# A change to a kernel

A Trainium2 kernel in raw Bass for eight cores. Each change is traced through the code before it is run; then its result is given, and at the end why.

## The inputs

From the reference program:

~~~python
D_MODEL = 2048
BATCH = 4
SEQ = 2048
DEPTH = 1
D_MIX = D_MODEL
D_RET = D_MIX // 2
D_S5 = D_MIX - D_RET
RET_HEADS = 4
RET_HEAD_DIM = D_RET // RET_HEADS
RET_CHUNK = 128
S5_GROUP = 16
S5_GROUPS = D_S5 // S5_GROUP
S5_STATE = 64
S5_DT_MIN = 0.001
S5_DT_MAX = 0.1
D_FF = -(-8 * D_MODEL // (3 * 256)) * 256
N_PROJ = 4 * D_RET + D_S5
ROPE_BASE = 10000.0
EPS = 1e-6
def setup_inputs(seed: int = 0) -> dict:
    key = jax.random.key(seed)
    ks = jax.random.split(key, 24)
    f32 = jnp.float32
    def nrm(k, shape, scale):
        return jax.random.normal(k, shape, f32) * scale
    n_idx = jnp.arange(S5_STATE, dtype=f32)
    x = nrm(ks[0], (BATCH, SEQ, D_MODEL), 1.0)
    c = nrm(ks[1], (BATCH, D_MODEL), 1.0)
    w_ada = nrm(ks[2], (DEPTH, D_MODEL, 6 * D_MODEL), D_MODEL ** -0.5)
    b_ada = nrm(ks[3], (DEPTH, 6 * D_MODEL), 0.01)
    norm1_w = 1.0 + nrm(ks[4], (DEPTH, D_MODEL), 0.02)
    w_in = nrm(ks[5], (DEPTH, D_MODEL, N_PROJ), D_MODEL ** -0.5)
    ret_norm_w = 1.0 + nrm(ks[6], (DEPTH, D_RET), 0.02)
    s5_a_re = -0.5 + nrm(ks[7], (DEPTH, S5_GROUPS, S5_STATE), 0.01)
    s5_a_im = math.pi * n_idx + nrm(ks[8], (DEPTH, S5_GROUPS, S5_STATE), 0.01)
    s5_log_step = jax.random.uniform(ks[9], (DEPTH, S5_GROUPS), f32,
                                     math.log(S5_DT_MIN), math.log(S5_DT_MAX))
    s5_b_re = nrm(ks[10], (DEPTH, S5_GROUPS, S5_STATE, S5_GROUP), (2 * S5_GROUP) ** -0.5)
    s5_b_im = nrm(ks[11], (DEPTH, S5_GROUPS, S5_STATE, S5_GROUP), (2 * S5_GROUP) ** -0.5)
    s5_c_re = nrm(ks[12], (DEPTH, S5_GROUPS, S5_GROUP, S5_STATE), 0.5)
    s5_c_im = nrm(ks[13], (DEPTH, S5_GROUPS, S5_GROUP, S5_STATE), 0.5)
    s5_d = nrm(ks[14], (DEPTH, S5_GROUPS, S5_GROUP), 1.0)
    w_glu = nrm(ks[15], (DEPTH, D_S5, D_S5), D_S5 ** -0.5)
    b_glu = nrm(ks[16], (DEPTH, D_S5), 0.01)
    w_out = nrm(ks[17], (DEPTH, D_MIX, D_MODEL), D_MIX ** -0.5)
    norm2_w = 1.0 + nrm(ks[18], (DEPTH, D_MODEL), 0.02)
    w_gate_up = nrm(ks[19], (DEPTH, D_MODEL, 2 * D_FF), D_MODEL ** -0.5)
    w_down = nrm(ks[20], (DEPTH, D_FF, D_MODEL), D_FF ** -0.5)
    final_norm_w = 1.0 + nrm(ks[21], (D_MODEL,), 0.02)
    return {'x': x, 'c': c, 'w_ada': w_ada, 'b_ada': b_ada, 'norm1_w': norm1_w,
            'w_in': w_in, 'ret_norm_w': ret_norm_w,
            's5_a_re': s5_a_re, 's5_a_im': s5_a_im, 's5_log_step': s5_log_step,
            's5_b_re': s5_b_re, 's5_b_im': s5_b_im, 's5_c_re': s5_c_re, 's5_c_im': s5_c_im,
            's5_d': s5_d, 'w_glu': w_glu, 'b_glu': b_glu, 'w_out': w_out,
            'norm2_w': norm2_w, 'w_gate_up': w_gate_up, 'w_down': w_down,
            'final_norm_w': final_norm_w}
~~~

## The kernel

This version passes the check below. Parts that the changes do not touch are left out, as marked.

~~~python
import collections
import numpy as np
import concourse.bass as bass
import concourse.mybir as mybir
from concourse.bass_utils import run_bass_kernel_spmd
F32 = mybir.dt.float32
BF16 = mybir.dt.bfloat16
AF = mybir.ActivationFunctionType
ALU = mybir.AluOpType
AX = mybir.AxisListType
D = 2048
NT = 1024
# ... lines 13 to 19 left out
RING = [("A", a) for a in range(8)] + [
    ("U", 0), ("A", 8), ("KV", 0), ("A", 9), ("KV", 1), ("A", 10), ("U", 1), ("A", 11), ("KV", 2), ("A", 12), ("KV", 3), ("A", 13),
    ("QK", 0), ("A", 14), ("VG", 0), ("A", 15), ("GLU", 0), ("A", 16), ("QK", 1), ("A", 17), ("VG", 1), ("A", 18),
    ("QK", 2), ("A", 19), ("VG", 2), ("A", 20), ("QK", 3), ("A", 21), ("VG", 3), ("A", 22), ("A", 23),
    ("WO", 0), ("WO", 1), ("WO", 2), ("WO", 3)]
SLOT = {tile: q for q, tile in enumerate(RING)}
class Names:
    pass
def declare(nc):
# ... lines 29 to 31 left out
    d.xm = din("xm", [NT, D]); d.xp = din("xp", [NP, D])
    d.pmask = din("pmask", [128, 1]); d.cT = din("cT", [128, 16])
    d.w_ada = din("w_ada", [24, 128, 8192]); d.b_ada = din("b_ada", [1, 6 * D]); d.b_adaT = din("b_adaT", [128, 96])
    d.n1w = din("n1w", [128, 16]); d.n2w = din("n2w", [128, 16]); d.fnw = din("fnw", [1, D])
# ... lines 36 to 44 left out
    d.ident = din("ident", [128, 128]); d.tri = din("tri", [128, 128])
# ... lines 46 to 50 left out
    d.out = nc.dram_tensor("out", [NT, D], F32, kind="ExternalOutput").ap()
# ... lines 52 to 55 left out
class Map:
    def __init__(self, nc, base):
        self.nc, self.at = nc, base
    def __call__(self, name, shape, dt=F32):
        n = int(np.prod(shape[1:])) * (2 if dt == BF16 else 4)
        off = self.at
        self.at = off + -(-n // 32) * 32
        assert self.at <= 229344, (name, self.at)
        return self.nc.alloc_sbuf_tensor_at(name, list(shape), dt, offset=off)
def place(nc):
    t = Names()
    m = Map(nc, 16512)
    t.identb = m("identb", [128, 128], BF16)
    t.a2 = m("a2", [128, 16]); t.sh2 = m("sh2", [128, 16])
    t.ssq = m("ssq", [128, 16]); t.rstd = m("rstd", [128, 16])
# ... lines 71 to 79 left out
    t.cT = m("cT_sb", [128, 16]); t.condb = m("condb", [128, 16], BF16)
# ... lines 81 to 83 left out
    t.crep = m("crep", [128, 16, 128], BF16)
    zone = m.at
    t.hp = m("hp", [128, 16, NP], BF16); t.hm = m("hm", [128, 16, NT], BF16)
    ring = m.at
    t.ring = [m(f"ring{i}", [128, 8192], BF16) for i in range(3)]
# ... lines 89 to 94 left out
    m = Map(nc, x)
    t.xs = [m(f"xs{i}", [128, D]) for i in range(2)]; t.xn = [m(f"xn{i}", [128, D], BF16) for i in range(2)]
    t.junk = m("junk", [128, D], BF16)
    assert m.at <= y
    m = Map(nc, y)
    t.Are, t.Aim, t.dtt, t.ar, t.ph, t.cre, t.cim, t.tA, t.tB, t.tC, t.tD = [m("s5_" + n, [128, 32]) for n in "Are Aim dtt ar ph cre cim tA tB tC tD".split()]
    t.E = m("s5_E", [128, 17, 32])
    vb = m.at
    t.eA, t.eF, t.mag, t.PWre, t.PWim = [m("s5_" + n, [128, 17, 32]) for n in "eA eF mag PWre PWim".split()]
    t.Bre, t.Bim, t.Cre, t.Cim, t.Crn, t.bbre, t.bbim, t.tE = [m("s5_" + n, [128, 32, 16]) for n in "Bre Bim Cre Cim Crn bbre bbim tE".split()]
    t.pb = [m(f"pb{i}", [128, 4, 9, 16]) for i in range(2)]
    t.Bst = [m(f"Bst{r}", [128, 4, 8, 16], BF16) for r in range(2)]
    t.CLb = [[m(f"CLb{r}{i}", [128, 4, 9, 16], BF16) for r in range(2)] for i in range(2)]
# ... lines 108 to 113 stand in the diff
    t.ssmg = m("ssmg", [128, 8, NT], BF16); t.stateb = m("stateb", [128, 4, 512], BF16)
    heads = m.at
    t.iota = m("iota_sb", [128, 256])
    t.cosp = [m(f"cosp{i}", [128, 128]) for i in range(2)]; t.sinp = [m(f"sinp{i}", [128, 128]) for i in range(2)]
    t.cosC = [m(f"cosC{i}", [128, 256]) for i in range(3)]; t.sinC = [m(f"sinC{i}", [128, 256]) for i in range(3)]
    t.frac = m("frac", [128, 256]); t.fabs = m("fabs", [128, 256]); t.prod = m("prod", [128, 256]); t.turn = m("turn", [128, 256])
    t.m1 = m("m1", [128, 2, 256]); t.m2 = m("m2", [128, 2, 256]); t.w = m("w_s5", [128, 2, 256]); t.r = m("r_s5", [128, 2, 256])
    t.m3 = m("m3", [128, 2, 128]); t.m4 = m("m4", [128, 2, 128])
    t.sp = [m(f"sprev{i}", [128, 2, 128], BF16) for i in range(2)]
# ... lines 123 to 126 left out
    m = Map(nc, y)
    t.mixT = m("mixT", [128, 8, NT], BF16)
    m = Map(nc, heads)
    t.g1bc = m("g1bc", [128, D]); t.g2bc = m("g2bc", [128, D])
# ... lines 131 to 134 left out
    m = Map(nc, x)
# ... lines 136 to 139 left out
    m = Map(nc, zone)
# ... lines 141 to 145 left out
    m = Map(nc, zone)
    t.xres = m("xres", [128, 8, D])
    place_ffn(nc, t, fixb, ring, x, y, heads)
    t.b = [nc.alloc_psum_tensor(f"bank{i}", [128, 512], F32) for i in range(8)]
    return t
def place_ffn(nc, t, fixb, ring, x, y, heads):
    wo = [ring + 16384 * (SLOT["WO", i] % 3) for i in range(3)]
    tail = Map(nc, heads + 16384)
    t.h2T = [tail(f"h2T{i}", [128, NT], BF16) for i in range(12)]
    crep = Map(nc, t.crep_at)
    t.h2T += [crep(f"h2T{i}", [128, NT], BF16) for i in range(12, 14)]
    m = Map(nc, wo[1])
# ... lines 158 to 160 left out
    m = Map(nc, wo[0])
    t.wgu += [m(f"wgu{i}", [128, 2, 16, 128], BF16) for i in range(1, 3)]
    m = Map(nc, wo[2])
    t.act = [m(f"act{i}", [128, NT], BF16) for i in range(8)]
    m = Map(nc, heads)
    t.act += [m(f"act{i}", [128, NT], BF16) for i in range(8, 12)]
    m = Map(nc, x + 16384)
    t.dw = [m(f"dw{i}", [128, 512]) for i in range(2)]
    t.xn2 = [m(f"xn2_{i}", [128, D], BF16) for i in range(2)]
    assert m.at <= y
    m = Map(nc, x + 18432)
    t.sgb = [m(f"sgb{i}", [128, 512], BF16) for i in range(2)]
    t.act += [m(f"act{i}", [128, NT], BF16) for i in range(12, 16)]
    m = Map(nc, y + 18432)
    t.act.append(m("act16", [128, NT], BF16))
    assert m.at <= heads
    m = Map(nc, fixb)
    t.act.append(m("act17", [128, NT], BF16))
    assert m.at <= t.crep_at
    wd = [Map(nc, x), Map(nc, y)]
    t.wd = [m(f"wd{i}", [128, 18, 512], BF16) for i, m in enumerate(wd)]
    wl = [Map(nc, x), Map(nc, y)]
    t.wl = [wl[i % 2](f"wl{i}", [128, 8, 512], BF16) for i in range(4)]
    m = Map(nc, heads + 16384)
    t.fnw = m("fnw_sb", [128, D]); t.ob = [m(f"ob{i}", [128, D]) for i in range(2)]
    m = Map(nc, y + 16384)
    t.junk2 = m("junk2", [128, D], BF16)
    m = Map(nc, t.crep_at)
# ... lines 189 to 195 stand in the diff
    "pe_qk rot rot_out pe_vg vg pe_sc scv sca pe_out gst gmv gsr grs yn rtok pe_rt mix "
    "pe_glu sgl ms "
    "pe_wo wm xo n2_sq n2_sr n2_rs n2_xn n2_tr n2_h n2_hv mod2 "
    "pe_gu sl act dmul pe_dn xd fsq fsr frs fob"
).split()
class Sems(collections.namedtuple("Sems", SEM_NAMES)):
    pass
def semaphores(nc):
    s = Sems(*[nc.alloc_semaphore(n) for n in SEM_NAMES])
    def slots(name, k):
        return [nc.alloc_semaphore(f"{name}{i}") for i in range(k)]
    s.d_ring = slots("d_ring", 3); s.d_xs = slots("d_xs", 3); s.d_st = slots("d_st", 2); s.d_mat = slots("d_mat", 2)
# ... lines 208 to 219 left out
def consumed(s, q):
    kind, i = RING[q]
    if kind == "A":
        return s.pe_ada, i + 1
    if kind == "U":
# ... lines 225 to 234 left out
def landed(e, s, kind, i):
    q = SLOT[kind, i]
    e.wait_ge(s.d_ring[q % 3], 16 * (q // 3 + 1))
    return q % 3
def run(kind, first, n):
    return [(kind, first + i) for i in range(n)]
PROJ = (run("U", 0, 16) + run("A", 8, 1) + run("KV", 0, 8) + run("A", 9, 1) + run("KV", 8, 8) + run("A", 10, 1)
        + run("U", 16, 16) + run("A", 11, 1) + run("KV", 16, 8) + run("A", 12, 1) + run("KV", 24, 8) + run("A", 13, 1)
        + run("QK", 0, 8) + run("A", 14, 1) + run("VG", 0, 8) + run("A", 15, 1) + run("GLU", 0, 16) + run("A", 16, 1)
        + run("QK", 8, 8) + run("A", 17, 1) + run("VG", 8, 8) + run("A", 18, 1) + run("QK", 16, 8) + run("A", 19, 1)
        + run("VG", 16, 8) + run("A", 20, 1) + run("QK", 24, 8) + run("A", 21, 1) + run("VG", 24, 8) + run("A", 22, 2)
# ... lines 246 to 248 left out
def proj_free(e, s, r):
# ... lines 250 to 252 left out
    if kind == "U":
        e.wait_ge(s.u, i + 1)
    elif kind == "KV":
        e.wait_ge(s.vp, i + 1)
        e.wait_ge(s.krot, 2 * i + 2)
    elif kind == "QK":
        e.wait_ge(s.rot, 2 * i + 2)
    elif kind == "VG":
        e.wait_ge(s.vg, 2 * i + 2)
    elif kind == "GLU":
        e.wait_ge(s.sgl, i + 1)
    elif kind == "A":
        e.wait_ge(s.ada, i + 1)
    else:
        e.wait_ge(s.wm, i + 1)
# ... lines 268 to 274 stand in the diff
            return half, r - base
    return None, None
PIECES = [(b, 128 * b, min(512, 1024 - 128 * b)) for b in range(8)] + [(b, 128 * b + 512, 512 - 128 * b) for b in range(4)]
POFF = [sum(1024 - 128 * x for x in range(b)) for b in range(8)]
def ffn_tile(i):
    part = 0
    while i >= 4 * PARTS[part] + 32:
        i -= 4 * PARTS[part] + 32
        part += 1
    return part, i
def ffn_index(part, j):
    return sum(4 * n + 32 for n in PARTS[:part]) + j
def down_tile(part, q):
    return (q // 4, q % 4) if part == 2 else (q % 8, q // 8)
def strided(x):
    return x.rearrange("(c i) f -> i c f", i=8)
def sp_program(nc, d, t, s):
    e = nc.sync
    e.dma_start(out=t.cT[:], in_=d.cT[:]).then_inc(s.d_c, 16)
    def tokens(i):
# ... lines 295 to 301 stand in the diff
    tokens(1); tokens(2)
# ... lines 303 to 311 stand in the diff
        i = cc % 2
        e.wait_ge(s.clb, 2 * cc + 2)
        for r in range(2):
            e.dma_start(out=d.cls[cc, :, r, :].rearrange("p (a b) -> p a b", a=4), in_=t.CLb[i][r][:, :, 0:8, :].rearrange("p a e c -> p a (e c)")).then_inc(s.d_st[i], 16)
# ... lines 316 to 325 stand in the diff
        if cc >= 2:
            e.wait_ge(s.pe_y, 4 * (cc - 1))
        else:
            e.wait_ge(s.tz, 2)
        e.dma_start(out=t.w1[i][:], in_=d.w1s[cc].rearrange("p (a r n) -> p a r n", a=4, r=2)).then_inc(s.d_mat[i], 16)
        e.dma_start(out=t.cl[i][:], in_=d.cls[cc].rearrange("p r (a b) -> p r a b", a=4)).then_inc(s.d_mat[i], 16)
        for k in range(8):
            e.dma_start(out=t.T[i][16 * k:16 * k + 16, :, 0:(k + 1) * 16], in_=d.ks[cc, :, :, (7 - k) * 16:128]).then_inc(s.d_mat[i], 16)
    def rotary(n):
# ... lines 335 to 356 left out
    for x, seg, sem in ((t.g1bc, 2, s.d_g1), (t.g2bc, 5, s.d_g2)):
        e.dma_start(out=x[:], in_=d.b_ada[0:1, seg * D:(seg + 1) * D].partition_broadcast(128)).then_inc(sem, 16)
# ... lines 359 to 361 left out
    for tt in (0, 1, 2, 4, 5, 6, 7, 3):
# ... lines 363 to 368 left out
        e.dma_start(out=t.xres[:, tt, :], in_=strided(d.xm)[tt]).then_inc(s.d_xres[tt], 16)
# ... lines 370 to 376 left out
def pool_program(nc, d, t, s):
    e = nc.gpsimd
    src = {"A": d.w_ada, "U": d.w_u, "KV": d.w_kv, "QK": d.w_qk, "VG": d.w_vg, "WO": d.w_out}
    def load(q):
        if q >= 3:
            sem, n = consumed(s, q - 3)
            e.wait_ge(sem, n)
        kind, i = RING[q]
        if kind == "A":
            seg, cg = ADA[i]
            w = d.w_ada[seg * 4 + cg]
# ... lines 388 to 398 stand in the diff
    e.wait_ge(s.p_dve, P_PW)
    pb = Chain(e, s.pbk)
    def c_powers(cc):
        k = slice(4 * cc, 4 * cc + 4)
        def C(x):
            return x[:, k, :].unsqueeze(2).to_broadcast([128, 4, 9, 16])
        def W(x):
            return x[:, 8:17, k].rearrange("p e k -> p k e").unsqueeze(3).to_broadcast([128, 4, 9, 16])
        x, y = t.pb
        if cc >= 2:
            e.wait_ge(s.pe_prep, 3 * (cc - 2) + 3)
            e.wait_ge(s.d_st[cc % 2], 64 * (cc // 2))
        if cc:
            e.wait_ge(s.clb, 2 * cc)
        pb(e.tensor_tensor(x[:], C(t.Cre), W(t.PWre), op=ALU.mult))
        pb(e.tensor_tensor(y[:], C(t.Cim), W(t.PWim), op=ALU.mult)); pb.sync()
        e.tensor_tensor(t.CLb[cc % 2][0][:], x[:], y[:], op=ALU.subtract).then_inc(s.clb, 1)
        e.wait_ge(s.clb, 2 * cc + 1)
# ... lines 417 to 435 stand in the diff
            e.wait_ge(s.pe_st, n - 2)
        e.tensor_tensor(t.kp[n % 3][:, 0, :], t.ra[:, 0, :], t.rb[:, 1, :], op=ALU.subtract).then_inc(s.kp, 1)
        e.tensor_tensor(t.kp[n % 3][:, 1, :], t.ra[:, 1, :], t.rb[:, 0, :], op=ALU.add).then_inc(s.kp, 1)
    def previous_states(k):
        e.wait_ge(s.m34, 2 * k + 2)
        if k >= 2:
            e.wait_ge(s.pe_y, k - 1)
        e.tensor_tensor(t.sp[k % 2][:, 0, :], t.m3[:, 0, :], t.m4[:, 1, :], op=ALU.subtract).then_inc(s.sprev, 1)
        e.tensor_tensor(t.sp[k % 2][:, 1, :], t.m3[:, 1, :], t.m4[:, 0, :], op=ALU.add).then_inc(s.sprev, 1)
# ... lines 445 to 457 left out
        half, n = s5_slot(r)
# ... lines 459 to 464 left out
        half, n = s5_slot(r)
# ... lines 466 to 475 left out
    for r in range(MAIN):
# ... lines 477 to 481 left out
        if kind == "U" and i % 16 == 15 or kind == "KV" and i % 8 == 7:
            load(q); load(q + 1)
# ... lines 484 to 510 left out
    for i in range(3):
        load(q); load(q + 1)
        q += 2
    for h in range(1, 4):
# ... lines 515 to 517 left out
        load(q); load(q + 1); load(q + 2); load(q + 3)
        q += 4
    gate(3)
    while q < len(RING):
        load(q)
# ... lines 523 to 552 left out
def pe_program(nc, d, t, s):
# ... lines 554 to 556 left out
    def ada(r, a):
        bank = r % 3 if a >= 8 else a % 2
        if a >= 8:
            proj_free(e, s, r)
        elif a >= 2:
            e.wait_ge(s.ada, a - 1)
        w = t.ring[landed(e, s, "A", a)]
        for kc in range(16):
            ins = e.matmul(t.b[bank][:], t.crep[:, kc, :], w[:, kc * 512:(kc + 1) * 512], start=(kc == 0), stop=(kc == 15))
        ins.then_inc(s.pe_ada, 1)
    def normed(i):
        e.wait_ge(s.n1_xn, i + 1)
# ... lines 569 to 575 stand in the diff
    def s5_matrices(cc):
        def free(q):
            if q >= 2:
                e.wait_ge(s.prep, q - 1)
        e.wait_ge(s.bst, 2 * cc + 2)
        q = 3 * cc
        free(q)
        for pair in range(4):
            for r in range(2):
                k = pair * 2 + r
                ins = e.transpose(bank_bf(t, 6 + q % 2)[:, k * 128:(k + 1) * 128], t.Bst[r][:, pair].rearrange("p a b -> p (a b)"), t.identb[:])
        ins.then_inc(s.pe_prep, 1)
        e.wait_ge(s.clb, 2 * cc + 2)
        e.wait_ge(s.d_Dd, 16)
        for half in range(2):
            q = 3 * cc + 1 + half
            free(q)
            rows = slice(64 * half, 64 * half + 64)
            for pair in range(4):
                g = 8 * cc + 2 * pair + half
                for r in range(2):
                    ins = e.matmul(t.b[6 + q % 2][0:16, pair * 128:(pair + 1) * 128], t.Bst[r][rows, pair, 0, :],
                                   t.CLb[cc % 2][r][rows, pair, 1:9, :].rearrange("p a b -> p (a b)"), start=(r == 0), stop=(r == 1))
                    if r == 0:
                        e.matmul(t.b[6 + q % 2][0:16, pair * 128 + 112:(pair + 1) * 128], t.identb[0:16, 0:16], t.Dd[:, g * 16:(g + 1) * 16], start=False, stop=False)
# ... lines 601 to 611 stand in the diff
        w = t.ring[landed(e, s, "U", cg)] if j == 0 and blk == 0 else t.ring[SLOT["U", cg] % 3]
        x = t.hm if blk else t.hp
        proj_free(e, s, r)
        if r < 2:
            e.wait_ge(s.ada, 7 + r)
        for kc in range(16):
            if r == 0:
                e.wait_ge(s.modp, kc + 1)
            elif r == 8:
                e.wait_ge(s.modm, kc + 1)
            ins = e.matmul(t.b[r % 3][:], x[:, kc, j::8] if blk else x[:, kc, j * 128:(j + 1) * 128], w[:, kc * 512:(kc + 1) * 512], start=(kc == 0), stop=(kc == 15))
        ins.then_inc(s.pe_u, 1)
    def kv_tile(r, n):
        h, tt = divmod(n, 8)
        w = t.ring[landed(e, s, "KV", h) if tt == 0 else SLOT["KV", h] % 3]
        proj_free(e, s, r)
        for kc in range(16):
            ins = e.matmul(t.b[r % 3][:], t.hp[:, kc, tt * 128:(tt + 1) * 128], w[:, kc * 512:(kc + 1) * 512], start=(kc == 0), stop=(kc == 15))
# ... lines 630 to 634 left out
            e.wait_ge(s.st, n // 8)
        if n == 0:
            e.wait_ge(s.prep, 24)
        for dc in range(2):
            ins = e.matmul(t.b[7][:, dc * 256:(dc + 1) * 256], t.kp[n % 3][:, dc, :], t.vp[n % 3][:], start=(n % 8 == 0 and dc == 0), stop=(n % 8 == 7), skip_group_check=True)
        ins.then_inc(s.pe_st, 1)
    def u_blocks(k):
        if k % 16 == 0:
            e.wait_ge(s.u, 16 * (k // 16 + 1))
# ... lines 644 to 650 stand in the diff
                ins = e.transpose(bank_bf(t, 4)[:, (2 * g + blk) * 128:(2 * g + blk + 1) * 128], t.utok[:, blk, l + g, :], t.identb[:])
        ins.then_inc(s.pe_trp, 1)
    def s_block(k):
        cc = k // 4
        if k % 4 == 0:
            e.wait_ge(s.d_mat[cc % 2], 160 * (cc // 2 + 1))
        e.wait_ge(s.ub, k + 1)
        if k:
            e.wait_ge(s.m12, 2 * k)
# ... lines 660 to 663 left out
    def outputs(k):
        cc = k // 4
# ... lines 666 to 668 left out
        elif k % 4 == 0:
# ... lines 670 to 677 left out
    def to_features(cc, half):
# ... lines 679 to 682 left out
        for i in range(4 * half, 4 * half + 4):
            ins = e.transpose(bank_bf(t, 4)[:, (4 + i % 4) * 128:(5 + i % 4) * 128], t.gy[:, 7 - i, :, :].rearrange("p g c -> p (g c)"), t.identb[:])
        ins.then_inc(s.pe_ft, 1)
    def s5_before(r):
        half, n = s5_slot(r)
# ... lines 688 to 692 left out
        if 0 <= n < 16:
            if n == 0 and half:
                e.wait_ge(s.ft, 8)
            elif n >= 8 and n % 4 < 2:
# ... lines 697 to 699 left out
        half, n = s5_slot(r)
# ... lines 701 to 707 left out
    for r in range(MAIN):
        kind, i = PROJ[r]
        s5_before(r)
        if kind == "U":
            u_tile(r, i)
            if i in (16, 17):
                kv_state(i - 2)
        elif kind == "KV":
            kv_tile(r, i)
            if i % 16 >= 2:
                kv_state(i - 2)
# ... lines 719 to 724 stand in the diff
        h, p = divmod(j, 8)
        w = t.ring[landed(e, s, "QK", h) if p == 0 else SLOT["QK", h] % 3]
        g, half = (p % 4) // 2, p % 2
        col = (p // 4) * 256 + half * 128
        proj_free(e, s, r)
        for kc in range(16):
            ins = e.matmul(t.b[r % 3][:], w[:, kc * 512 + col:kc * 512 + col + 128], t.hm[:, kc, g * 512:(g + 1) * 512], start=(kc == 0), stop=(kc == 15))
        ins.then_inc(s.pe_qk, 1)
    def vg_tile(r, j):
        h, tt = divmod(j, 8)
        w = t.ring[landed(e, s, "VG", h) if tt == 0 else SLOT["VG", h] % 3]
        proj_free(e, s, r)
        for kc in range(16):
            ins = e.matmul(t.b[r % 3][:], t.hm[:, kc, tt * 128:(tt + 1) * 128], w[:, kc * 512:(kc + 1) * 512], start=(kc == 0), stop=(kc == 15))
# ... lines 739 to 758 left out
    def retention(h):
        e.wait_ge(s.vg, 16 * h + 16)
        e.wait_ge(s.st, h + 1)
        for a in range(8):
# ... lines 763 to 766 left out
            elif i >= 4 and i % 2 == 0:
# ... lines 768 to 778 left out
    def ret_transpose(h, half):
# ... lines 780 to 782 left out
        for dc in range(2):
            for i in range(4):
                ins = e.transpose(bank_bf(t, 3)[:, (dc * 4 + i) * 128:(dc * 4 + i + 1) * 128], t.rtok[4 * half + i][:, dc * 128:(dc + 1) * 128], t.identb[:])
        ins.then_inc(s.pe_rt, 1)
        done.rt += 1
    def glu(r0):
        w = t.ring[landed(e, s, "GLU", 0)]
# ... lines 790 to 797 left out
    for h in range(4):
# ... lines 799 to 807 left out
        ada(r, (14, 17, 19, 21)[h])
# ... lines 809 to 816 left out
        ada(r, (15, 18, 20, 22)[h])
        r += 1
        if h == 3:
            ada(r, 23)
            r += 1
        scores(h)
        if h == 0:
            glu(r)
            r += 16
            ada(r, 16)
            r += 1
    def wo_part(w, kcs):
        p, tt, cg = w // 16, (w % 16) // 2, w % 2 + 2 * (w // 16)
        wt = t.ring[landed(e, s, "WO", cg) if tt == 0 else SLOT["WO", cg] % 3]
        for kc in kcs:
            src = t.mixT[:, kc, tt::8] if kc < 8 else t.mixS[:, kc - 8, tt * 128:(tt + 1) * 128]
            ins = e.matmul(t.b[(r + w) % 3][:], src, wt[:, kc * 512:(kc + 1) * 512], start=(kc == 8), stop=(kc == 7))
        return ins
    def norm2_transpose(tt):
        e.wait_ge(s.n2_xn, tt + 1)
        for half in range(2):
# ... lines 838 to 840 left out
            for f in range(8):
                ins = e.transpose(bank_bf(t, 4 + j % 4)[:, f * 128:(f + 1) * 128], t.xn2[tt % 2][:, (half * 8 + f) * 128:(half * 8 + f + 1) * 128], t.identb[:])
# ... lines 843 to 860 left out
    def ffn_free(i):
# ... lines 862 to 867 left out
        elif j % 2:
# ... lines 869 to 898 left out
                    e.wait_ge(s.act, (FIRST[part] + fi + 1) * 2)
                ins = e.matmul(t.b[i % 8][:], t.act[fi][:, tt * 128:(tt + 1) * 128], w[:, fi, :], start=(fi == 0), stop=(fi == n - 1))
            ins.then_inc(s.pe_dn, 1)
            i += 1
def act_program(nc, d, t, s):
    e = nc.scalar
    e.wait_ge(s.d_c, 16)
    e.activation(t.condb[:], t.cT[:], AF.Silu).then_inc(s.condb, 1)
    def square(i):
# ... lines 908 to 920 stand in the diff
            e.copy(h[:, half * 8:half * 8 + 8, c:c + 128], bank_bf(t, XB[j % 3]).rearrange("p (a b) -> p a b", a=8)).then_inc(s.n1_h, 1)
    def s5_matrices(cc):
        i = cc % 2
        if cc >= 2:
            e.wait_ge(s.d_st[i], 64 * (cc // 2))
        for k in range(3):
            q = 3 * cc + k
            e.wait_ge(s.pe_prep, q + 1)
            if k == 0:
                e.copy(t.w1o[i][:], bank_bf(t, 6 + q % 2)).then_inc(s.prep, 1)
            else:
                e.copy(t.ko[i][:, k - 1::2, :], t.b[6 + q % 2][0:16, :].rearrange("p (a b) -> p a b", a=4)).then_inc(s.prep, 1)
    square(0); square(1); square(2)
    e.wait_ge(s.d_lam, 64)
    e.activation(t.dtt[:], t.dtt[:], AF.Exp).then_inc(s.p_act, 1)
# ... lines 936 to 942 stand in the diff
    e.activation(t.mag[:], t.eA[:], AF.Exp).then_inc(s.p_act, 1)
    token_tiles(1)
    e.wait_ge(s.p_dve, P_F)
    e.activation(t.PWim[:], t.eF[:], AF.Sin, scale=TWO_PI).then_inc(s.p_act, 1)
# ... lines 947 to 956 stand in the diff
            e.wait_ge(s.m34, 2 * k - 4)
        e.wait_ge(s.fr2, k + 1)
        e.activation(t.sinC[i][:], t.frac[:], AF.Sin, scale=-TWO_PI).then_inc(s.tab, 1)
        e.activation(t.fabs[:], t.frac[:], AF.Abs).then_inc(s.tab1, 1)
        e.wait_ge(s.tab1, k + 1)
        e.activation(t.cosC[i][:], t.fabs[:], AF.Sin, scale=-TWO_PI, bias=t.halfpi[:, 0:1]).then_inc(s.tab, 1)
    def turns(k):
        if k == 0:
            e.wait_ge(s.d_iota, 16)
        else:
            e.wait_ge(s.fr2, k)
        e.activation(t.prod[:], t.iota[:], AF.Copy, scale=t.ph8[:, k:k + 1]).then_inc(s.prod, 1)
    def u_tile(r, i):
        cg, j = divmod(i, 16)
# ... lines 971 to 977 stand in the diff
        dst = t.utok[:, blk, :, 16 * (7 - j):16 * (8 - j)]
        src = t.b[r % 3][:].rearrange("p (a b) -> p a b", b=16)
        if blk:
            e.copy(dst, src).then_inc(s.u, 1)
        else:
            e.activation(dst, src, AF.Copy, scale=t.pmask[:, 0:1]).then_inc(s.u, 1)
    def prefix_value(r, n):
        h, tt = divmod(n, 8)
# ... lines 986 to 994 left out
    def u_blocks(k):
# ... lines 996 to 998 left out
        e.copy(t.ub[k % 4][:], bank_bf(t, 4)[:, 0:512].rearrange("p (a b) -> p a b", a=2)).then_inc(s.ub, 1)
# ... lines 1000 to 1005 left out
    def to_features(cc, half):
        e.wait_ge(s.pe_ft, 2 * cc + half + 1)
        e.copy(t.ssmg[:, cc, half * 512:half * 512 + 512], bank_bf(t, 4)[:, 512:1024]).then_inc(s.ft, 1)
    def s5_last(r):
        half, n = s5_slot(r)
# ... lines 1011 to 1013 left out
        if n == -1:
            turns(k + 1)
        if -1 <= n < 15:
            tables(k + 1)
        if -1 <= n < 14:
            turns(k + 2)
    def s5_first(r):
        half, n = s5_slot(r)
        if half is None:
            return
        if 0 <= n < 16:
            u_blocks(16 * half + n)
        if n >= 7 and n % 4 in (3, 0):
            to_features(4 * half + (n - 7) // 4, (n + 1) % 4)
        if n >= 6 and n % 4 == 2:
            gelu(4 * half + n // 4 - 1)
    for r in range(MAIN):
        kind, i = PROJ[r]
# ... lines 1032 to 1037 stand in the diff
            if i in (10, 26):
                state(i // 8 - 1)
            prefix_value(r, i)
        if r in LATE:
            s5_matrices(LATE[r])
        s5_last(r)
    def vg_tile(r, j):
        h, tt = divmod(j, 8)
        e.wait_ge(s.pe_vg, j + 1)
# ... lines 1047 to 1062 left out
    def mixed(h, half):
# ... lines 1064 to 1067 left out
        for dc in range(2):
            e.activation(t.mixT[:, 2 * h + dc, half * 512:half * 512 + 512], bank_bf(t, 3)[:, dc * 512:dc * 512 + 512], AF.Copy, scale=t.rnw[:, 2 * h + dc:2 * h + dc + 1]).then_inc(s.mix, 1)
# ... lines 1070 to 1099 left out
    def square2(tt):
# ... lines 1101 to 1103 left out
        e.activation(t.junk2[:], t.xres[:, tt, :], AF.Square, accum_out=t.ssq2[:, tt:tt + 1]).then_inc(s.n2_sq, 1)
        e.wait_ge(s.n2_sq, tt + 1)
        e.activation(t.rstd2[:, tt:tt + 1], t.ssq2[:, tt:tt + 1], AF.Sqrt, scale=1.0 / D, bias=t.eps[:, 0:1]).then_inc(s.n2_sr, 1)
    def normed2(tt):
# ... lines 1108 to 1110 left out
        for f in range(8):
            e.activation(t.h2T[f][:, tt * 128:(tt + 1) * 128], bank_bf(t, 4 + 2 * tt % 4)[:, f * 128:(f + 1) * 128], AF.Identity,
# ... lines 1113 to 1125 left out
    for tt in range(8):
# ... lines 1127 to 1130 left out
        e.activation(t.junkf[:], t.xres[:, tt, :], AF.Square, accum_out=q).then_inc(s.fsq, 1)
        e.wait_ge(s.fsq, tt + 1)
        e.activation(t.rstdf[:, tt:tt + 1], q, AF.Sqrt, scale=1.0 / D, bias=t.eps[:, 0:1]).then_inc(s.fsr, 1)
P_EA, P_F, P_PW = 6, 12, 14
def dve_program(nc, d, t, s):
    e = nc.vector
    p = Chain(e, s.p_dve)
    vc = Chain(e, s.vchain)
    p(e.memset(t.halfpi[:], TWO_PI / 4))
    p(e.memset(t.eps[:], EPS))
    e.wait_ge(s.condb, 1)
    e.tensor_copy(t.crep[:], t.condb[:].unsqueeze(2).to_broadcast([128, 16, 128])).then_inc(s.crep, 1)
# ... lines 1143 to 1146 left out
    def magnitudes():
        e.wait_ge(s.d_lam, 64)
        e.wait_ge(s.p_act, 1)
        v(e.tensor_tensor(t.ar[:], t.Are[:], t.dtt[:], op=ALU.mult))
        v(e.tensor_tensor(t.tA[:], t.Aim[:], t.dtt[:], op=ALU.mult))
        v(e.tensor_scalar(t.ph[:], t.tA[:], 1.0 / TWO_PI, None, op0=ALU.mult))
        v(e.tensor_tensor(t.eA[:], t.E[:], b17(t.ar), op=ALU.mult))
        assert p.n == P_EA
    def turns():
        v(e.tensor_scalar(t.tB[:], t.ph[:], 8.0, None, op0=ALU.mult))
        v(e.tensor_scalar(t.tC[:], t.tB[:], ROUND, -ROUND, op0=ALU.add, op1=ALU.add))
        v(e.tensor_tensor(t.ph8[:], t.tB[:], t.tC[:], op=ALU.subtract))
        v(e.tensor_tensor(t.eF[:], t.E[:], b17(t.ph), op=ALU.mult))
        e.wait_ge(s.p_act, 2)
        v(e.tensor_scalar(t.eA[:], t.eF[:], ROUND, -ROUND, op0=ALU.add, op1=ALU.add))
        v(e.tensor_tensor(t.eF[:], t.eF[:], t.eA[:], op=ALU.subtract))
        assert p.n == P_F
    def input_matrices():
        e.wait_ge(s.p_act, 5)
        e.wait_ge(s.d_s5, 64)
        v(e.tensor_tensor(t.PWre[:], t.PWre[:], t.mag[:], op=ALU.mult))
        v(e.tensor_tensor(t.PWim[:], t.PWim[:], t.mag[:], op=ALU.mult))
        assert p.n == P_PW
        v(e.tensor_copy(t.rho[:], t.mag[:, 8, :]))
        lre, lim = t.PWre[:, 1, :], t.PWim[:, 1, :]
        v(e.tensor_scalar(t.tA[:], lre, -1.0, None, op0=ALU.add))
        v(e.tensor_tensor(t.tB[:], t.Are[:], t.Are[:], op=ALU.mult))
        v(e.tensor_tensor(t.tC[:], t.Aim[:], t.Aim[:], op=ALU.mult))
        v(e.tensor_tensor(t.tB[:], t.tB[:], t.tC[:], op=ALU.add))
        v(e.reciprocal(t.tD[:], t.tB[:]))
        v(e.tensor_tensor(t.cre[:], t.tA[:], t.Are[:], op=ALU.mult))
        v(e.tensor_tensor(t.tC[:], lim, t.Aim[:], op=ALU.mult))
        v(e.tensor_tensor(t.cre[:], t.cre[:], t.tC[:], op=ALU.add))
        v(e.tensor_tensor(t.cre[:], t.cre[:], t.tD[:], op=ALU.mult))
        v(e.tensor_tensor(t.cim[:], lim, t.Are[:], op=ALU.mult))
        v(e.tensor_tensor(t.tC[:], t.tA[:], t.Aim[:], op=ALU.mult))
        v(e.tensor_tensor(t.cim[:], t.cim[:], t.tC[:], op=ALU.subtract))
        v(e.tensor_tensor(t.cim[:], t.cim[:], t.tD[:], op=ALU.mult))
        def bc(x):
            return x[:].unsqueeze(2).to_broadcast([128, 32, 16])
        v(e.tensor_tensor(t.bbre[:], t.Bre[:], bc(t.cre), op=ALU.mult))
        v(e.tensor_tensor(t.tE[:], t.Bim[:], bc(t.cim), op=ALU.mult))
        v(e.tensor_tensor(t.bbre[:], t.bbre[:], t.tE[:], op=ALU.subtract))
        v(e.tensor_tensor(t.bbim[:], t.Bim[:], bc(t.cre), op=ALU.mult))
        v(e.tensor_tensor(t.tE[:], t.Bre[:], bc(t.cim), op=ALU.mult))
        v(e.tensor_tensor(t.bbim[:], t.bbim[:], t.tE[:], op=ALU.add))
        e.wait_ge(s.d_small, 96)
        e.tensor_scalar(t.vdecm[:], t.vdecay[:], t.pmask[:, 0:1], None, op0=ALU.mult).then_inc(s.vdec, 1)
    def b_powers(cc):
        k = slice(4 * cc, 4 * cc + 4)
        def B(x):
            return x[:, k, :].unsqueeze(2).to_broadcast([128, 4, 8, 16])
        def W(x):
            return x[:, 0:8, k].rearrange("p e k -> p k e").unsqueeze(3).to_broadcast([128, 4, 8, 16])
        x, y = t.vb
        if cc:
            e.wait_ge(s.pe_prep, 3 * cc)
            e.wait_ge(s.bst, 2 * cc)
        for r, (pa, pb, op) in enumerate(((t.PWre, t.PWim, ALU.subtract), (t.PWim, t.PWre, ALU.add))):
            vb(e.tensor_tensor(x[:], B(t.bbre), W(pa), op=ALU.mult))
            vb(e.tensor_tensor(y[:], B(t.bbim), W(pb), op=ALU.mult)); vb.sync()
            e.tensor_tensor(t.Bst[r][:], x[:], y[:], op=op).then_inc(s.bst, 1)
            e.wait_ge(s.bst, 2 * cc + r + 1)
    vb = Chain(e, s.vbk)
    def ada(a):
        seg, cg = ADA[a]
        bank = t.b[PLACE["A", a] % 3 if a >= 8 else a % 2]
        c = slice(cg * 512, (cg + 1) * 512)
        f = slice(4 * cg, 4 * cg + 4)
        e.wait_ge(s.pe_ada, a + 1)
        if seg in (2, 5):
            g = t.g1bc if seg == 2 else t.g2bc
            e.wait_ge(s.d_g1 if seg == 2 else s.d_g2, 16)
            e.tensor_tensor(g[:, c], bank[:], g[:, c], op=ALU.add).then_inc(s.ada, 1)
            return
        vc.sync()
        if a > 8:
            e.wait_ge(s.mod2, a - 8)
        for i in range(4):
            ins = e.scalar_tensor_tensor(t.diag[:, i, :], bank[:, i * 128:(i + 1) * 128], 1.0, t.identb[:], op0=ALU.mult, op1=ALU.mult, accum_out=t.ared[:, i:i + 1])
        ins.then_inc(s.ada, 1)
        e.wait_ge(s.ada, a + 1)
        b = t.badaT[:, seg * 16 + 4 * cg:seg * 16 + 4 * cg + 4]
        if seg in (0, 3):
            out = t.sh1 if seg == 0 else t.sh2
            ins = e.tensor_tensor(out[:, f], t.ared[:], b, op=ALU.add)
        else:
            out, w = (t.a1, t.n1w) if seg == 1 else (t.a2, t.n2w)
            vc(e.scalar_tensor_tensor(t.ared2[:], t.ared[:], 1.0, b, op0=ALU.add, op1=ALU.add)); vc.sync()
            ins = e.tensor_tensor(out[:, f], t.ared2[:], w[:, f], op=ALU.mult)
        if seg in (0, 1):
            vc(ins); vc.sync()
        else:
            ins.then_inc(s.mod2, 1)
    def normed(i):
        q = t.rstd[:, i:i + 1]
        e.wait_ge(s.n1_sr, i + 1)
        e.reciprocal(q, q).then_inc(s.n1_rs, 1)
# ... lines 1245 to 1277 stand in the diff
        e.wait_ge(s.turn, k + 1)
        e.wait_ge(s.prod, k + 1)
        e.scalar_tensor_tensor(t.frac[:], t.turn[:], ROUND, t.prod[:], op0=ALU.subtract, op1=ALU.subtract).then_inc(s.fr2, 1)
    def two(x, c=slice(0, 256)):
        return x[:, c].unsqueeze(1).to_broadcast([128, 2, c.stop - c.start])
    def rotate(k):
        S = t.b[5][:].rearrange("p (a b) -> p a b", a=2)
        e.wait_ge(s.pe_S, k + 1)
        e.wait_ge(s.tab, 2 * k + 2)
# ... lines 1287 to 1314 left out
        half, n = s5_slot(r)
# ... lines 1316 to 1322 left out
        half, n = s5_slot(r)
# ... lines 1324 to 1329 left out
    for r in range(MAIN):
# ... lines 1331 to 1334 left out
        elif kind == "A":
            ada(i)
        s5_last(r)
    def qk_tile(r, j):
        h, q = divmod(j, 8)
        g, half = (q % 4) // 2, q % 2
# ... lines 1341 to 1345 left out
        elif q == 4 and h == 0:
# ... lines 1347 to 1383 left out
    for h in range(4):
# ... lines 1385 to 1391 left out
        ada((14, 17, 19, 21)[h])
        ada((15, 18, 20, 22)[h])
        if h == 3:
            ada(23)
        scores(h)
        if h == 0:
# ... lines 1398 to 1401 left out
            ada(16)
# ... lines 1403 to 1417 left out
    def normed2(tt):
        e.wait_ge(s.n2_tr, 2 * tt + 2)
        for f in range(8, 16):
            e.tensor_scalar(t.h2T[f][:, tt * 128:(tt + 1) * 128], bank_bf(t, 5 + 2 * tt % 4)[:, (f - 8) * 128:(f - 7) * 128],
# ... lines 1422 to 1488 left out
def make_in_maps(inp):
# ... lines 1490 to 1519 left out
    def beside(a, b):
        return weights(np.concatenate([a.reshape(D, 4, 1, 256), b.reshape(D, 4, 1, 256)], axis=2).reshape(D, 2048), 512)
# ... lines 1522 to 1525 left out
    common = dict(
# ... lines 1527 to 1535 left out
        ident=np.eye(128, dtype=f32), tri=np.triu(np.ones((128, 128), f32)),
# ... lines 1537 to 1541 left out
    for r in range(8):
        b, half = r // 2, r % 2
        m = dict(common)
        here = slice(half * 1024, half * 1024 + 1024)
        m["xm"] = np.ascontiguousarray(x[b, here])
# ... lines 1547 to 1561 left out
        b, half = r // 2, r % 2
        out[b, half * 1024:(half + 1) * 1024] = res.results[r]["out"]
    return out
~~~

## The check

Each version is built for the chip and then run in the instruction-level simulator with its race detector on. The run must end, and the outputs must be finite and agree with the reference within bounds. A version can fail by a data race, a semaphore race, a deadlock, NaN or inf, wrong values, a read of memory that it has not written, or a refusal by the build. The simulator fills memory that was never written with NaN and refuses most reads of bytes that still belong to an earlier tile.

## Change 1, to the kernel above

~~~diff
--- before.py
+++ after.py
@@ -108,6 +108,8 @@
     t.w1o = [m(f"w1o{i}", [128, 1024], BF16) for i in range(2)]; t.ko = [m(f"ko{i}", [16, 8, 128], BF16) for i in range(2)]
     t.Dd = m("Dd", [16, 1024], BF16)
     t.xs.append(m("xs2", [128, D]))
+    m = Map(nc, ring + 16384 * (SLOT["A", 8] % 3))
+    t.xm = [m(f"xm{i}", [128, D]) for i in range(2)] + t.xs[2:]
     m = Map(nc, vb)
     t.vb = [m(f"vb{i}", [128, 4, 8, 16]) for i in range(2)]
     m = Map(nc, y)
@@ -189,7 +191,7 @@
     t.junkf = m("junkf", [128, D], BF16)
 SEM_NAMES = (
     "d_c d_cond d_small d_identb d_lam d_s5 d_Dd d_iota d_fnw d_kq d_g1 d_g2 "
-    "condb crep pe_ada ada vchain p_dve p_act n1_sq n1_sr n1_rs n1_xn n1_tr n1_h modp modm "
+    "condb crep pe_ada ada vchain p_dve p_act n1_sq n1_sr n1_rs n1_xn n1_tr n1_h n1_hv modp modm "
     "cneg vbk bst pbk clb pe_prep prep tz "
     "pe_u u prod turn fr2 tab1 tab ub pe_trp pe_S m12 w scan m34 sprev gelu pe_y pe_ft ft "
     "pe_kv krot kp vp vdec pe_st st "
@@ -268,7 +270,16 @@
 def bank_bf(t, i):
     return t.b[i][:].bitcast(BF16)
 XB = (3, 4, 5)
-LATE = {3: 3, 5: 4, 8: 5, 10: 6, 12: 7}
+LATE = {2: 6, 5: 7}
+def token_tile(t, i):
+    return (t.xs if i < 8 else t.xm)[i % 3]
+def normed_out(e, s, j):
+    if j < 16:
+        e.wait_ge(s.n1_h, j + 1)
+    elif j % 2:
+        e.wait_ge(s.n1_hv, (j - 16) // 2 + 1)
+    else:
+        e.wait_ge(s.n1_h, 16 + (j - 16) // 2 + 1)
 def s5_slot(r):
     for half, base in ((0, PLACE["KV", 0]), (1, PLACE["KV", 16])):
         if base - 1 <= r < base + 21:
@@ -295,7 +306,7 @@
         if i >= 3:
             e.wait_ge(s.n1_xn, i - 2)
         src = d.xp if i < 8 else d.xm
-        e.dma_start(out=t.xs[i % 3][:], in_=src[(i % 8) * 128:(i % 8 + 1) * 128, :]).then_inc(s.d_xs[i % 3], 16)
+        e.dma_start(out=token_tile(t, i)[:], in_=src[(i % 8) * 128:(i % 8 + 1) * 128, :]).then_inc(s.d_xs[i % 3], 16)
     tokens(0)
     for x, y in ((t.n1w, d.n1w), (t.n2w, d.n2w), (t.badaT, d.b_adaT)):
         e.dma_start(out=x[:], in_=y[:]).then_inc(s.d_cond, 16)
@@ -303,9 +314,11 @@
     for x, y in ((t.Are, d.A_re), (t.Aim, d.A_im), (t.dtt, d.LS)):
         e.dma_start(out=x[:], in_=y[:]).then_inc(s.d_lam, 16)
     e.dma_start(out=t.E[:], in_=d.E.rearrange("p (a b) -> p a b", b=32)).then_inc(s.d_lam, 16)
-    tokens(3)
+    for i in range(3, 6):
+        tokens(i)
     for x, y in ((t.Bre, d.B_re), (t.Bim, d.B_im), (t.Cre, d.C_re), (t.Cim, d.C_im)):
         e.dma_start(out=x[:], in_=y.rearrange("p (a b) -> p a b", b=16)).then_inc(s.d_s5, 16)
+    tokens(6); tokens(7)
     for x, y in ((t.pmask, d.pmask), (t.tri, d.tri), (t.rnw, d.rnw), (t.bglu, d.bglu), (t.kscale, d.kscale), (t.vdecay, d.vdecay)):
         e.dma_start(out=x[:], in_=y[:]).then_inc(s.d_small, 16)
     def store(cc):
@@ -316,10 +329,13 @@
         e.wait_ge(s.prep, 3 * cc + 3)
         e.dma_start(out=d.w1s[cc], in_=t.w1o[i][:]).then_inc(s.d_st[i], 16)
         e.dma_start(out=d.ks[cc], in_=t.ko[i][:]).then_inc(s.d_st[i], 16)
-    for i in range(4, 16):
+    for cc in range(6):
+        store(cc)
+    landed(e, s, "U", 0)
+    e.wait_ge(s.pe_ada, 7)
+    for i in range(8, 16):
         tokens(i)
-    for cc in range(8):
-        store(cc)
+    store(6); store(7)
     def mats(cc):
         i = cc % 2
         e.wait_ge(s.d_st[i], 64 * (cc // 2 + 1))
@@ -388,11 +404,17 @@
         else:
             w = d.w_glu if kind == "GLU" else src[kind][i]
         e.dma_start(out=t.ring[q % 3][:], in_=w).then_inc(s.d_ring[q % 3], 16)
+    def tokens_landed(i):
+        e.wait_ge(s.d_xs[i % 3], 16 * (i // 3 + 1))
+    e.dma_start(out=t.identb[:], in_=d.ident[:]).then_inc(s.d_identb, 16)
     load(0)
-    e.dma_start(out=t.identb[:], in_=d.ident[:]).then_inc(s.d_identb, 16)
-    load(1); load(2)
+    tokens_landed(2)
+    load(1)
+    tokens_landed(5)
+    load(2)
     e.dma_start(out=t.Dd[:], in_=d.Ddiag[:]).then_inc(s.d_Dd, 16)
-    load(3); load(4)
+    tokens_landed(7)
+    load(3)
     e.wait_ge(s.d_s5, 64)
     e.tensor_scalar(t.Crn[:], t.Cre[:], -1.0, None, op0=ALU.mult).then_inc(s.cneg, 1)
     e.wait_ge(s.cneg, 1)
@@ -417,19 +439,19 @@
         pb(e.tensor_tensor(x[:], C(t.Crn), W(t.PWim), op=ALU.mult))
         pb(e.tensor_tensor(y[:], C(t.Cim), W(t.PWre), op=ALU.mult)); pb.sync()
         e.tensor_tensor(t.CLb[cc % 2][1][:], x[:], y[:], op=ALU.subtract).then_inc(s.clb, 1)
-    for cc in range(2):
-        load(5 + cc)
+    for cc in range(5):
         c_powers(cc)
-    load(7); load(8); load(9)
-    c_powers(2)
+        load(4 + cc)
+    c_powers(5); c_powers(6)
+    c_powers(7)
+    tokens_landed(13)
     load(10)
     e.wait_ge(s.n1_xn, 16)
+    load(9)
     e.wait_ge(s.n1_sq, 16)
     e.wait_ge(s.n1_tr, 32)
     for i in range(2):
         e.memset(t.T[i][:], 0.0).then_inc(s.tz, 1)
-    for cc in range(3, 8):
-        c_powers(cc)
     def prefix_key(n):
         e.wait_ge(s.krot, 2 * n + 2)
         if n >= 3:
@@ -569,7 +591,7 @@
         for half in range(2):
             j = 2 * i + half
             if j >= 3:
-                e.wait_ge(s.n1_h, j - 2)
+                normed_out(e, s, j - 3)
             for f in range(8):
                 ins = e.transpose(bank_bf(t, XB[j % 3])[:, f * 128:(f + 1) * 128], t.xn[i % 2][:, (half * 8 + f) * 128:(half * 8 + f + 1) * 128], t.identb[:])
             ins.then_inc(s.n1_tr, 1)
@@ -601,11 +623,14 @@
             ins.then_inc(s.pe_prep, 1)
     e.wait_ge(s.crep, 1)
     e.wait_ge(s.d_identb, 16)
-    for a in range(8):
+    for a, tiles, blocks in ((0, (0,), ()), (1, (1, 2, 3), ()), (2, (4, 5), ()), (3, (6, 7), ()), (4, (), ()),
+                             (5, (), (0,)), (6, (), (1, 2)), (7, (), (3, 4))):
+        for i in tiles:
+            normed(i)
+        for cc in blocks:
+            s5_matrices(cc)
         ada(None, a)
-        normed(2 * a); normed(2 * a + 1)
-        if a >= 5:
-            s5_matrices(a - 5)
+    s5_matrices(5)
     def u_tile(r, i):
         cg, j = divmod(i, 16)
         blk, j = divmod(j, 8)
@@ -644,7 +669,7 @@
         if k:
             e.wait_ge(s.ub, k)
         if k == 0:
-            e.wait_ge(s.n1_h, 32)
+            normed_out(e, s, 30); normed_out(e, s, 31)
         l = 2 * (k % 16)
         for g in range(2):
             for blk in range(2):
@@ -719,6 +744,8 @@
         else:
             ada(r, i)
         s5_after(r)
+        if r < 8:
+            normed(8 + r)
         if r in LATE:
             s5_matrices(LATE[r])
     def qk_tile(r, j):
@@ -908,13 +935,13 @@
         e.wait_ge(s.d_xs[i % 3], 16 * (i // 3 + 1))
         if i:
             e.wait_ge(s.n1_sq, i)
-        e.activation(t.junk[:], t.xs[i % 3][:], AF.Square, accum_out=t.ssq[:, i:i + 1]).then_inc(s.n1_sq, 1)
+        e.activation(t.junk[:], token_tile(t, i)[:], AF.Square, accum_out=t.ssq[:, i:i + 1]).then_inc(s.n1_sq, 1)
         e.wait_ge(s.n1_sq, i + 1)
         if i == 0:
             e.wait_ge(s.p_dve, 2)
         e.activation(t.rstd[:, i:i + 1], t.ssq[:, i:i + 1], AF.Sqrt, scale=1.0 / D, bias=t.eps[:, 0:1]).then_inc(s.n1_sr, 1)
     def normed(i):
-        for half in range(2):
+        for half in range(2 if i < 8 else 1):
             j = 2 * i + half
             h, c = (t.hp, i * 128) if i < 8 else (t.hm, (i - 8) * 128)
             e.wait_ge(s.n1_tr, j + 1)
@@ -936,7 +963,7 @@
     def token_tiles(a):
         for i in (2 * a, 2 * a + 1):
             normed(i)
-            if i + 3 < 16:
+            if i + 3 < 8:
                 square(i + 3)
     token_tiles(0)
     e.wait_ge(s.p_dve, P_EA)
@@ -947,10 +974,10 @@
     e.activation(t.eA[:], t.eF[:], AF.Abs).then_inc(s.p_act, 1)
     e.wait_ge(s.p_act, 4)
     e.activation(t.PWre[:], t.eA[:], AF.Sin, scale=-TWO_PI, bias=t.halfpi[:, 0:1]).then_inc(s.p_act, 1)
-    for a in range(2, 8):
-        token_tiles(a)
-        if a >= 5:
-            s5_matrices(a - 5)
+    token_tiles(2); token_tiles(3)
+    for cc in range(6):
+        s5_matrices(cc)
+    square(8)
     def tables(k):
         i = k % 3
         if k >= 3:
@@ -971,7 +998,6 @@
         blk, j = divmod(j, 8)
         e.wait_ge(s.pe_u, i + 1)
         if i == 0:
-            e.wait_ge(s.n1_tr, 32)
             e.wait_ge(s.d_small, 96)
         if i == 16:
             e.wait_ge(s.pe_trp, 16)
@@ -1032,6 +1058,10 @@
         s5_first(r)
         if kind == "U":
             u_tile(r, i)
+            if r < 8:
+                if r < 7:
+                    square(9 + r)
+                normed(8 + r)
             if i == 17:
                 state(1)
         elif kind == "KV":
@@ -1245,33 +1275,53 @@
         e.wait_ge(s.n1_rs, i + 1)
         if i >= 2:
             e.wait_ge(s.n1_tr, 2 * i - 2)
-        e.tensor_scalar(t.xn[i % 2][:], t.xs[i % 3][:], q, None, op0=ALU.mult).then_inc(s.n1_xn, 1)
+        e.tensor_scalar(t.xn[i % 2][:], token_tile(t, i)[:], q, None, op0=ALU.mult).then_inc(s.n1_xn, 1)
     def modulate(h, fc, sem):
         e.tensor_scalar(h[:, fc, :], h[:, fc, :], t.a1[:, fc:fc + 1], t.sh1[:, fc:fc + 1], op0=ALU.mult, op1=ALU.add).then_inc(sem, 1)
     e.wait_ge(s.d_identb, 16)
-    for a in range(8):
-        normed(2 * a); normed(2 * a + 1)
-        if a == 0:
-            e.wait_ge(s.d_cond, 48)
-        ada(a)
-        if a == 0:
-            magnitudes()
-        elif a == 1:
-            turns()
-        elif a == 2:
-            input_matrices()
-        elif a in (4, 5, 7):
-            if a == 4:
-                e.wait_ge(s.n1_h, 16)
-            for fc in {4: range(8), 5: range(8, 12), 7: range(12, 16)}[a]:
-                modulate(t.hp, fc, s.modp)
-        if a in (3, 5, 6):
-            b_powers((3, 5, 6).index(a))
-    e.wait_ge(s.n1_h, 32)
+    def second_half(i):
+        c = (i - 8) * 128
+        e.wait_ge(s.n1_tr, 2 * i + 2)
+        e.tensor_copy(t.hm[:, 8:16, c:c + 128], bank_bf(t, XB[(2 * i + 1) % 3]).rearrange("p (a b) -> p a b", a=8)).then_inc(s.n1_hv, 1)
+    normed(0)
+    e.wait_ge(s.d_cond, 48)
+    ada(0)
+    normed(1); normed(2)
+    magnitudes()
+    normed(3)
+    ada(1)
+    turns()
+    normed(4); normed(5)
+    ada(2)
+    input_matrices()
+    normed(6); normed(7)
+    b_powers(0)
+    ada(3)
+    e.wait_ge(s.n1_h, 16)
+    for fc in range(8):
+        modulate(t.hp, fc, s.modp)
+    b_powers(1)
+    ada(4)
+    b_powers(2)
+    ada(5)
+    for fc in range(8, 12):
+        modulate(t.hp, fc, s.modp)
+    b_powers(3)
+    ada(6)
+    b_powers(4); b_powers(5)
+    ada(7)
+    for fc in range(12, 16):
+        modulate(t.hp, fc, s.modp)
+    for i in range(8, 16):
+        normed(i)
+        if i > 8:
+            second_half(i - 1)
+        if i in (8, 11):
+            b_powers(6 if i == 8 else 7)
+    second_half(15)
+    normed_out(e, s, 30)
     for fc in range(16):
         modulate(t.hm, fc, s.modm)
-    for cc in range(3, 8):
-        b_powers(cc)
     def phases(k):
         if k:
             e.wait_ge(s.tab, 2 * k)
~~~

### Trace

1. Hunks, in order.
- `place`: adds `t.xm`, two [128, 2048] fp32 tiles in a ring slot, plus `xs2`.
- `SEM_NAMES`: adds `n1_hv`.
- Helpers: `LATE = {2: 6, 5: 7}`, `token_tile`, `normed_out`.
- SP: tokens 3 to 7 issued earlier; stores 0 to 5 before tokens 8 to 15, gated by `landed(U, 0)` and `pe_ada` 7; stores 6 and 7 last.
- Pool: loads throttled by `tokens_landed`; `c_powers` all early; `load(10)` before `load(9)`.
- PE: new order of `normed`, `s5_matrices`, `ada`; `normed(8 + r)` after U tiles 0 to 7; `u_blocks(0)` waits for outputs 30 and 31.
- ACT: the second half of tiles 8 to 15 dropped; squares 8 to 15 moved late; `wait_ge(s.n1_tr, 32)` removed from `u_tile`.
- DVE: a straight-line order; new `second_half` copies PSUM to `hm[:, 8:16]`; `normed_out(e, s, 30)` before the `hm` modulation.

2. Ring overlay. `SLOT["A", 8]` is 9 and 9 % 3 = 0; the slot is 8192 × 2 = 16384 B and `xm0`, `xm1` take 2 × 8192 B, an exact fit. Slot 0 holds q = 0, 3, 6, 9. Token 9 goes to `xm[0]`, 10 to `xm[1]`, 8 and 11 to `xs2`. Can token 9 overwrite A6 while PE reads it? SP waits `pe_ada` 7, the seventh ada, A6. Can `load(9)` overwrite unread tokens? It follows `wait_ge(s.n1_xn, 16)`, and each `xn` follows `n1_sr`, which follows `n1_sq`. The later `n1_sq` 16 wait is therefore already implied.

3. Token reuse. Token 8 waits `n1_xn` 6, so tile 5 has left `xs2`. Token 12 waits `n1_xn` 10, so tile 9 has left `xm0`. Token 15 waits 13, so tile 12 has left it. `tokens_landed(7)` asks `d_xs[1]` for 48 (tokens 1, 4, 7) and `tokens_landed(13)` asks for 80 (1, 4, 7, 10, 13). Successive DMAs on one semaphore are separated by consumption of the earlier tile, so partial increments cannot mix.

4. Does the start deadlock? PE `normed(3)` needs `n1_xn` 4 and, for j = 7, `n1_h` 5, from ACT `normed(2)` after `P_EA`. DVE `magnitudes()` needs only `d_lam` and `p_act` 1. DVE `normed(3)` needs square 3 and `n1_tr` 4, both earlier. `turns()` follows `ada(1)`, whose PE part follows `normed(3)`; ACT's `P_F` wait comes after its own `normed(3)`. `input_matrices` waits `d_small` 96, issued after token 7, which needs `n1_xn` 5; DVE has done `normed(4)` and `normed(5)` by then. No cycle.

5. Middle of the preparation. `b_powers(1)` waits `pe_prep` 3, PE block 0, which sits after `ada(4)`; PE `ada(4)` needs `s.ada` 3, given by DVE `ada(2)`. `b_powers(4)` waits `pe_prep` 12: PE block 3 follows `ada(6)`, which needs `s.ada` 5, given before `b_powers(3)`. `c_powers(4)` waits `pe_prep` 9 and `d_st[0]` 128 (stores 0 and 2, each store adding 64). `c_powers(7)` needs `pe_prep` 18 and `d_st[1]` 192, stores 1, 3, 5, all ahead of SP's token 8. All of these close.

6. Late part. At r = 0 PE does the U tile, then `normed(8)`, after DVE `normed(8)`; ACT `square(8)` precedes the loop. At r = 2 PE block 6 needs `bst` 14 and `clb` 14: `b_powers(6)` runs at i = 8 and `c_powers(6)` is early. `b_powers(7)` at i = 11 waits `pe_prep` 21, supplied at r = 2 with ACT's `prep` from its own r = 2 slot. PE block 7 at r = 5 needs `bst` 16. At r = 8 `modm` follows PE `normed(15)`. It ends without a cycle.

7. PSUM. Token transposes use banks 3, 4, 5; projections 0 to 2; preparation 6 and 7. j = 20 waits `n1_hv` 1 for output 17, the earlier user of that bank; j = 31 waits output 28. `u_blocks(0)` at bank 4 waits `n1_h` 24 and `n1_hv` 8, which cover outputs 28 to 31. Banks close. `tensor_copy` reads PSUM and writes SBUF on VectorE, which is legal.

8. Removed `n1_tr` 32 before `utok`. The address of `utok` is in left-out lines. `pe_u` 1 implies `modp` 16, hence tiles 0 to 7 are out of `xs0` and `xs1`; tiles 8 onward avoid those two. Whether `utok` touches `xn` is not shown, so no fault is claimed.

9. `modulate(t.hp, 0..7)` now precedes `ada(4)`. The previous order gave 8 to 11 after `ada(5)` and 12 to 15 after `ada(7)`. That suits two A tiles per four chunks, so chunks 0 to 7 after `ada(3)` is plausible; the `ADA` order itself is not printed.

10. Now `hm`. `second_half(i)` writes `t.hm[:, 8:16, c:c + 128]` on DVE and increments `n1_hv`. The tail is `second_half(15)`, `normed_out(e, s, 30)`, then `modulate(t.hm, fc, s.modm)`. For j = 30 the wait is `n1_h` ≥ 16 + 7 + 1 = 24: ACT's first half of tile 15. Modulation of fc = 8 reads all 1024 columns of `hm[:, 8]`, including 896 to 1023 from `second_half(15)`. What orders that read after that write?

11. Candidate indirect orders. `n1_h` 24 needs `n1_tr` 31, i.e. PE j = 30, which waited output 27, `n1_hv` 6: tiles 8 to 13 only. `second_half(14)` and `second_half(15)` come after the last own-completion wait in `normed(15)` (`n1_rs` 16), and nothing later on DVE waits `n1_hv` 7 or 8. PE's wait for output 31 is in `u_blocks`, long after. So only queue order stands between the copies and the modulation.

12. Is queue order enough? The Trainium skill's VectorE page says the pipeline drain is no data-visibility fence and that a same-engine read after write needs a semaphore; it also measured that one intervening DVE op removes the stale read. Eight modulations intervene for fc = 8, so the values would probably be right on silicon, yet no semaphore orders the pair. The kernel's own style agrees: `b_powers` waits on `bst` even before overwriting a scratch it has just read, `vc.sync()` follows each `a1` write, and ACT waits `n1_sq` between two writes of `junk`. Before the change ACT wrote all of `hm` and DVE waited `n1_h` 32, so this hazard is new. The overwrite by the in-place modulation is unordered with the copies in the same way.

13. Forecast. Deadlock, slot reuse and banks close on the printed lines. The gap is DVE's in-place modulation of `hm[:, 8:16]` against its own last two `second_half` copies, with no `n1_hv` wait. It is present on every schedule, so the race detector should report it. The doubt is whether the detector accepts same-engine order with instructions between.

Verdict before the run: it fails with a data race (chance of passing: 25 in 100).

### Result

The version failed with a data race.

~~~text
RaceCondition: Single-core race (core 0)
READ(hm_75) without proper synchronization with prior op WRITE(hm_75) which is DVE instruction #183, but this READ is only synchronized with DVE instructions through #182.
Prior Instruction I-13345 : DVE TensorCopy out=[dt.bfloat16@hm_75_set+8960:[[16384, 128], [1024, 8], [1, 128]]] in=[dt.bfloat16@bank5_set:[[1024, 128], [1, 1024]]]  update:S[n1_hv]++1
Current Instruction I-13357 : DVE TensorScalarPtr out=[dt.bfloat16@hm_75_set+8192:[[16384, 128], [1, 1024]]] in=[dt.bfloat16@hm_75_set+8192:[[16384, 128], [1, 1024]], dt.float32@a1_56_set+8:[[16, 128], [1, 1]], dt.float32@sh1_57_set+8:[[16, 128], [1, 1]]] op0=AluOpType.mult reverse0=False op1=AluOpType.add reverse1=False apply_transpose=False is_tensor_scalar_addr=False is_scalar_tensor_tensor=False is_tensor_tensor_scan=False negate_second_output=False  update:S[modm]++1
~~~

## Trying a fix

Steps 10 to 13 found this: `hm_75_set+8960` is `second_half(14)` at fc 8, column 768, from `bank5`; the read at `+8192` is `modulate(t.hm, 8, s.modm)`. DVE instruction #183 lacks a completion wait. `normed_out(e, s, 31)` supplies `n1_hv` 8, covering both last copies.

~~~diff
--- before.py
+++ after.py
@@ -1321,4 +1321,5 @@
     second_half(15)
     normed_out(e, s, 30)
+    normed_out(e, s, 31)
     for fc in range(16):
         modulate(t.hm, fc, s.modm)
~~~

The eight `second_half` calls raise `n1_hv` to exactly 8, and all precede the new wait in DVE order, so it can be met and orders every copied column before `hm` is modulated. PE `normed(15)` waits for `n1_xn` 16, which DVE raises before the new wait, and for earlier outputs, so no cycle appears. The remaining risk is a fault hidden so far: the unprinted address of `utok` after the removed `n1_tr` 32 wait, or a left-out wait that still counts `n1_h` to 32. Chance of passing: 86 in 100.

The patched version passed the check.

The run confirms that `n1_hv` 8 orders every `second_half` copy before the `hm` modulation; the patched version was not run on a chip. It cures the fault and keeps the whole change. Chunks 0 to 7, which no `second_half` writes, now wait too; the wait could stand before chunk 8. The forecast's concerns about `utok` and left-out `n1_h` waits rested on unprinted lines, and the check showed no fault there.

## Why change 1 failed

The rule, from the message, is that DVE queue order alone does not order a read after a write; it takes a wait for a count that implies the writer's completion, or an explicit drain, between the two. Before the change ACT wrote all of `hm`, and DVE waited for `n1_h` 32.

On a chip, the skill page says the drain is no visibility fence, but measured that one intervening DVE op removes the stale read. At least eight intervene here, so harm is unlikely; not run.

The trace in hindsight. Steps 10 and 11 decided it, and both hold. Step 1 counts token 3 among the tokens issued earlier, but its place is unchanged; only tokens 4 to 7 moved up. The failing run settles the doubt of step 13: the detector does not accept DVE's same-engine order for this pair, even with instructions between. The patched version bears out the closures on deadlock, ring overlay and banks as far as the check sees them. Step 8 rested on the unprinted address of `utok`, and step 9 on the unprinted `ADA` order; both were marked as open.

To carry over. When part of a buffer's writing moves to the engine that later modifies that buffer in place, recount the wait before the modification: it must imply that the new writer's last write has completed, here through `n1_hv` 8.
